# A change to a kernel

A Trainium2 kernel in raw Bass. Each change is traced through the code before it is run; then its result is given, and at the end why.

## The inputs

From the reference program:

~~~python
D_MODEL = 1024
BATCH = 1
SEQ = 256
DEPTH = 2
N_A_LAYERS = DEPTH // 2
N_B_LAYERS = DEPTH - N_A_LAYERS
HEAD_DIM = 64
RWKV_HEADS = D_MODEL // HEAD_DIM
DECAY_LORA = 64
AAA_LORA = 64
GATE_LORA = 160
ATTN_HEADS = D_MODEL // HEAD_DIM
KV_HEADS = 4
GROUP = ATTN_HEADS // KV_HEADS
WINDOW = 128
BLOCK = 128
D_FF = 2816
CONV_WIDTH = 3
RMS_EPS = 1e-6
GN_EPS = 64e-5
NEG_INF = -1e30
N_MIXERS = 2
CHUNK = 128
GMLP_WIDTH = 2 * D_MODEL
GMLP_GROUPS = 8
GMLP_GROUP_DIM = GMLP_WIDTH // GMLP_GROUPS
FOX_HEAD_DIM = 64
FOX_HEADS = D_MODEL // FOX_HEAD_DIM
FOX_WIDTH = FOX_HEADS * FOX_HEAD_DIM
Q_BLOCK = 128
D_FF_2 = 4 * D_MODEL
N_GMLP = (DEPTH + 1) // 2
N_FOX = DEPTH // 2
LN_EPS = 1e-5
_drawn_inputs = setup_inputs
def setup_inputs(seed=0):
    out = dict(first_inputs(seed))
    for name, value in second_inputs(seed + 1).items():
        if name != "x":
            out[name + "_2"] = value
    return out
def setup_inputs(seed=0):
    import zlib
    import numpy as np
    out = dict(_drawn_inputs(seed))
    spreads = {}
    factors = {'w_decay1': 8.0,
     'w_decay2': 8.0,
     'sinks': 5.565,
     'conv_b': 3.408,
     'gmlp_ln_g_2': 8.0,
     'gmlp_ln_b_2': 8.0,
     'fox_q_g_2': 30.947,
     'fox_k_g_2': 33.54,
     'mix_norm_g_2': 5.824,
     'mlp_norm_g_2': 3.805}
    for name, (base, spread) in spreads.items():
        noise = np.random.default_rng([zlib.crc32(name.encode()), seed]).standard_normal(out[name].shape)
        drawn = base * np.exp(spread * noise) if base else spread * noise
        out[name] = __import__('jax').numpy.asarray(drawn.astype(out[name].dtype))
    for name, factor in factors.items():
        out[name] = (out[name] * factor).astype(out[name].dtype)
    return out
~~~

## The kernel

This version passes the check below. Parts that the changes do not touch are left out, as marked.

~~~python
from contextlib import ExitStack
import concourse.bass as bass
from concourse import mybir
ACT = mybir.ActivationFunctionType
ALU = mybir.AluOpType
F32 = mybir.dt.float32
F32R = mybir.dt.float32r
AXX = mybir.AxisListType.X
P = 128
T = 256
NT = T // P
D = 1024
NF = D // P
# ... lines 14 to 18 left out
NPG = 2048 // 256
# ... lines 20 to 28 left out
C_A, C_B, C_G, C_H = 0, 512, 1024, 1536
# ... lines 30 to 32 left out
F_QZ, F_KZ, F_V, F_G, F_WF, F_BF, F_WP = 0, 4096, 8192, 10240, 15776, 15904, 15905
F_CUM, F_T1, F_T2 = 12288, 12544, 12800
G_V, G_W, G_BS, G_LG, G_LB, G_U = 2048, 6144, 7168, 8192, 10240, 12288
def weight_stream(A):
    slots, at = [], {}
# ... lines 38 to 42 left out
        at[name] = len(slots)
# ... lines 44 to 95 left out
def build(nc, A, out):
    slots, at = weight_stream(A)
    special = [n for n, s in enumerate(slots) if s[0] in ("L1A", "L1G", "L2", "G2")]
    def unit0(n):
        return 2 * (n - sum(s < n for s in special))
# ... lines 101 to 103 left out
    with ExitStack() as ctx:
# ... lines 105 to 108 left out
        x_sb = sb("x_sb", [P, NT, D])
        xs = sb("xs", [P, NT, D])
# ... lines 111 to 113 left out
        xn_hi = sb("xn_hi", [P, NF, T], F32R)
        xn_lo = sb("xn_lo", [P, NF, T], F32R)
# ... lines 116 to 125 left out
        stat = sb("stat", [P, 48])
# ... lines 127 to 130 left out
        ps = ctx.enter_context(nc.psum_tensor("ps", [P, 4096], F32))
        def S(off, n=2048):
            return sc_[:, off:off + n]
        def bank(b, n=512, off=0):
            return ps[:, 512 * b + off:512 * b + off + n]
        def acc(tok, half=None, base=0):
            if half is None:
                return ps[:, 512 * base + 1024 * tok:512 * base + 1024 * tok + 1024]
            return bank(base + 2 * tok + half)
# ... lines 140 to 143 left out
        hT = sc_[:, S_H:S_H + NF * (T + 1)].rearrange("p (f t) -> p f t", t=T + 1)
        tg0, tg1 = tg[:, 0, :], tg[:, 1, :]
        k_norm = xs[0:H, 0, P:P + T]
# ... lines 147 to 153 left out
        fqs = stat[:, 40:41]
        YG = S(S_R).rearrange("p (n c) -> p n c", c=D)
# ... lines 156 to 167 left out
            def S(off, n):
                if g < 2:
                    return sc_[:, off:off + n]
                return place[off // 2048][:, off % 2048:off % 2048 + n]
# ... lines 172 to 190 left out
        head_cols = xs[:, 0, 0:P].rearrange("p (f h) -> p f h", h=H)
        head_rows = xs[0:H, 1, :].rearrange("p (f c) -> p f c", c=P)
# ... lines 193 to 206 left out
        lo_done = sem("lo_done")
# ... lines 208 to 217 left out
        x_ready = sem("x_ready")
# ... lines 219 to 223 left out
        xs_done = sem("xs_done")
        tr_done = sem("tr_done")
        hT_done = sem("hT_done")
        xhi_done = sem("xhi_done")
        xlo_done = sem("xlo_done")
# ... lines 229 to 265 left out
        act_done = sem("act_done")
# ... lines 267 to 318 left out
        def kind(n):
            return "D" if slots[n][0] in ("D", "DK") else "U"
        def raw_unit(n, j):
            r = raw[:, n % RAW, :]
            if kind(n) == "D":
                return r[:, 1024 * j:1024 * j + 1024]
            return r.rearrange("p (k c) -> p k c", c=256)[:, :, 128 * j:128 * j + 128]
        def ring_unit(buf, m, n):
            r = buf[:, m % RING, :]
            return r if kind(n) == "D" else r.rearrange("p (k c) -> p k c", c=128)
# ... lines 329 to 353 left out
            return nc.tensor.matmul(o, l, r, start=start, stop=stop, skip_group_check=True)
        def u_unit(pe, m, o, mhi, mlo, i=None, first_split=None, split_done=xlo_done):
# ... lines 356 to 363 stand in the diff
                last = mm(o, wl, mhi[:, k, :], False, k == NF - 1)
            return last.then_inc(unit_done, 1)
        def d_unit(pe, m, lhi, llo, first, final, i=None, base=0):
            u = 0 if i is None else 12 * i
            pe.wait_ge(lo_done, u + m + 1)
            wh, wl = uhi[:, m % RING, :], ulo[:, m % RING, :]
            for tok in range(NT):
                t = slice(P * tok, P * tok + P)
                for half in range(2):
                    c = slice(512 * half, 512 * half + 512)
                    mm(acc(tok, half, base), lhi[:, t], wh[:, c], first, False)
                    mm(acc(tok, half, base), lhi[:, t], wl[:, c], False, False)
                for half in range(2):
                    c = slice(512 * half, 512 * half + 512)
                    last = mm(acc(tok, half, base), llo[:, t], wh[:, c], False, final)
            return last.then_inc(unit_done, 1)
        def d_last_pair(pe, m, lhi, llo, base=0):
            for tok in range(NT):
                t = slice(P * tok, P * tok + P)
                for j in range(2):
                    if tok == 0:
                        pe.wait_ge(lo_done, m + j + 1)
                    wh, wl = uhi[:, (m + j) % RING, :], ulo[:, (m + j) % RING, :]
                    for half in range(2):
                        c = slice(512 * half, 512 * half + 512)
                        mm(acc(tok, half, base), lhi[:, j, t], wh[:, c], False, False)
                        mm(acc(tok, half, base), lhi[:, j, t], wl[:, c], False, False)
                    for half in range(2):
                        c = slice(512 * half, 512 * half + 512)
                        last = mm(acc(tok, half, base), llo[:, j, t], wh[:, c], False, j == 1)
                    if tok == 1:
                        last.then_inc(unit_done, 1)
                    elif j == 1:
                        last.then_inc(tok_ps, 1)
        def d_gemm(pe, name, lhi, llo, nk=NF, base=0, before=None, by_token=False):
            m0 = unit0(at[name])
            for k in range(nk - 2 if by_token else nk):
                if before is not None:
                    before(k)
                d_unit(pe, m0 + k, lhi[:, k, :], llo[:, k, :], k == 0, k == nk - 1, base=base)
            if by_token:
                if before is not None:
                    before(nk - 2)
                d_last_pair(pe, m0 + nk - 2, lhi[:, nk - 2:nk, :], llo[:, nk - 2:nk, :], base)
        block = ctx.enter_context(nc.Block())
        @block.sync
        def _(sp):
            for n in range(NT):
                sp.dma_start(x_sb[:, n, :], A["x"][0][P * n:P * n + P, :]).then_inc(x_in[n], 16)
            def load(n, i=None):
# ... lines 414 to 431 left out
                elif s[0] == "D":
# ... lines 433 to 460 left out
            for n in range(0, at["ffn0"]):
                load(n)
            ffn_stream(at["ffn0"], 2, RAW, 4, 3 * NP1)
# ... lines 464 to 466 left out
            for n in range(at["gv"], at["mlp0"]):
                load(n)
            ffn_stream(at["mlp0"], 1, RAW, 4, 2 * NP2)
# ... lines 470 to 472 left out
            for n, s in enumerate((x_tok, x_ready)):
                sp.wait_ge(s, 8)
                sp.dma_start(out[0][P * n:P * n + P, :], x_sb[:, n, :]).then_inc(out_done, 16)
# ... lines 476 to 479 left out
        def _(pool):
            steps = [0]
            def step(ins):
                steps[0] += 1
                ins.then_inc(pool_step, 1)
                pool.wait_ge(pool_step, steps[0])
            def keep(view, pattern, base, cm, op=ALU.is_ge, fill=0.0):
                step(nc.gpsimd.affine_select(out=view, in_=view, compare_op=op, fill=fill, base=base,
                                             pattern=pattern, channel_multiplier=cm))
            def head_selectors():
                nc.gpsimd.memset(head_cols, 1.0)
                step(nc.gpsimd.memset(head_rows, 1.0))
                for u in range(2):
                    keep(head_cols[64 * u:64 * u + 64], [[-2, NF], [1, H]], -u, 0, ALU.is_equal)
                keep(head_rows.rearrange("p f (u c) -> p f u c", c=HD), [[-2, NF], [-1, 2], [0, HD]], 0, 1,
# ... lines 495 to 537 left out
            pool.wait_ge(tr_done, 4)
# ... lines 539 to 549 left out
            pool.wait_ge(ee_done, 1)
            nc.gpsimd.tensor_tensor(S(S_R), S(S_R), S(S_X), ALU.mult).then_inc(rdec_done, 1)
            pool.wait_ge(x_ready, 1)
# ... lines 553 to 559 stand in the diff
            pool.sem_inc(kz_built, 1)
            step(nc.gpsimd.memset(S(AT_MASK, 384), 0.0))
            for o in (0, 256):
                keep(S(AT_MASK + o, P), [[-1, P]], 0, 1, fill=-1e30)
            keep(S(AT_MASK + 128, P), [[1, P]], -1, -1, fill=-1e30)
            pool.dma_start(S(AT_SINK, H), A["sinks"][0:1, :].to_broadcast([P, H])).then_inc(aux_in, 16)
            pool.sem_inc(mask_done, 1)
            pool.wait_ge(x_ready, 3)
            pool.dma_start(S(G_W, 1024).rearrange("p (g s) -> p g s", s=P),
                           A["gmlp_w_s_2"][0].rearrange("g t s -> t g s")).then_inc(aux_in, 16)
            pool.dma_start(S(G_BS, 1024), A["gmlp_b_s_2"].rearrange("a g t -> a (g t)").to_broadcast([P, 1024]))\
# ... lines 571 to 577 stand in the diff
            bf = A["fox_b_f_2"].rearrange("a (j u) -> u j a", u=2)
            for u in range(2):
                pool.dma_start(S(F_BF, 1)[8 * u:8 * u + 8, :], bf[u], allow_slow_non_contiguous=True)\
                    .then_inc(aux_in, 16)
            pool.wait_ge(aux_in, 16 * 8)
            nc.gpsimd.tensor_copy(S(F_WP, 128).rearrange("p (k u j) -> p k u j", u=2, j=8),
                                  S(F_WF, 128).rearrange("p (k j u) -> p k u j", u=2, j=8)).then_inc(wf_done, 1)
# ... lines 585 to 590 stand in the diff
            step(nc.gpsimd.memset(S(AT_MASK, 384), 0.0))
            for o in (0, 256):
                keep(S(AT_MASK + o, P), [[-1, P]], 0, 1, fill=-3e38)
# ... lines 594 to 599 left out
        def _(pe):
            def transposes(e, src):
                for b in range(4):
                    for f in range(2):
                        for tok in range(NT):
                            c = (2 * b + f) * P
                            last = nc.tensor.transpose(bank(b, P, T * f + P * tok), src[:, tok, c:c + P], ident[:, :])
# ... lines 607 to 614 stand in the diff
                        if tok == 1:
                            last.then_inc(tr_done, 1)
            def proj(name, q0, mhi, mlo, pairs=4, first_split=None, split_done=xlo_done, between=None):
                m0 = unit0(at[name])
                for q in range(pairs):
# ... lines 620 to 623 left out
                    for j in range(2):
                        u_unit(pe, m0 + 2 * q + j, bank(4 + (q0 + q) % 4, T, T * j), mhi, mlo,
                                      first_split=first_split if q == 0 and j == 0 else None,
                                      split_done=split_done)
# ... lines 628 to 632 left out
            def head_sums(sq, b):
                for f in range(NF):
                    last = mm(bank(b, T)[0:H, :], head_cols[:, f, :], sq[:, f, :], f == 0, f == NF - 1)
# ... lines 636 to 646 left out
            proj("r", 0, xn_hi, xn_lo, first_split=0, split_done=rlo_done)
# ... lines 648 to 658 left out
            for j in range(2):
                pe.wait_ge(mix_done, 4 + j)
                for k in range(NF):
                    last = mm(bank(j, T)[64 * j:64 * j + 64, :], l1a[:, 128 * k + 64 * j:128 * k + 64 * j + 64],
                              mixes[j][:, k, :], k == 0, k == NF - 1)
# ... lines 664 to 668 left out
            for c0, c1 in ((0, 128), (128, 160)):
                for k in range(NF):
                    last = mm(bank(2 + c0 // 128, T)[0:c1 - c0, :], l1g[:, 160 * k + c0:160 * k + c1],
                              mixes[0][:, k, :], k == 0, k == NF - 1)
                last.then_inc(lora_ps, 1)
            pe.wait_ge(landed[special[2] % RAW], landed_at(special[2]))
            for j in range(2):
                pe.wait_ge(lora_done, j + 1)
                for q in range(4):
                    pe.wait_ge(proj_done, 8 + 4 * j + q - 3)
                    for t in range(2):
                        f = 2 * q + t
                        hj = slice(64 * j, 64 * j + 64)
# ... lines 682 to 688 left out
            d_gemm(pe, "v", xn_hi, xn_lo)
# ... lines 690 to 692 left out
            for tok in range(NT):
                for f in range(NF):
# ... lines 695 to 707 left out
            def core(quad, g, name):
                k = stage_no[(quad, g, name)]
                jt, c = pair_of(quad, g), quad % 2
                ck = slice(P * c, P * c + P)
# ... lines 712 to 717 left out
                if name in ("sc0", "sc1"):
                    u = int(name[2])
                    h = slice(64 * u, 64 * u + 64)
# ... lines 721 to 726 left out
                else:
# ... lines 728 to 735 left out
                    for u in range(2):
                        hc = slice(HD * (2 * jt + u), HD * (2 * jt + u) + HD)
# ... lines 738 to 742 left out
                        V = xs[:, c, hc]
# ... lines 744 to 776 left out
                        if name in ("y", "rhs") and c == 1:
                            h = slice(64 * u, 64 * u + 64)
# ... lines 779 to 797 left out
            for tok in range(NT):
# ... lines 799 to 801 left out
                    last = mm(o, tg1[0:32, P * tok:P * tok + P], g2[0:32, 1024 + 512 * half:1536 + 512 * half],
                              False, True)
# ... lines 804 to 811 stand in the diff
                    k = 0 if i is None else 2 * i
                    m = m0 if p == 0 else m0 + 4 + 6 * (p - 1) if p < NP1 - 1 else m0 + 6 * NP1 - 10
                    for part in range(2):
                        if p >= 2:
                            pe.wait_ge(tap_done, 2 * k + 2 * (HP0 + p) - 3 + part)
                        for j in range(2):
                            u_unit(pe, m + 2 * part + j, bank(4 + 2 * (p % 2) + part, T, T * j),
                                   xn_hi, xn_lo, i, split if p == 0 and part == 0 and j == 0 else None)
                def down(q, i=None):
# ... lines 821 to 823 left out
                    if q == NP1 - 1:
                        d_last_pair(pe, m, hid(xm_hi, b), hid(xm_lo, b))
                        return
                    for j in range(2):
                        d_unit(pe, m + j, hid(xm_hi, b)[:, j, :], hid(xm_lo, b)[:, j, :],
# ... lines 829 to 846 left out
            for e in range(4):
                pe.wait_ge(lo_done, m + e + 1)
                pe.wait_ge(xlo_done, 8 * 2 + 2 * e + 2)
                wh, wl = (b[:, (m + e) % RING, :].rearrange("p (k c) -> p k c", c=512) for b in (uhi, ulo))
                for j in range(2):
                    k = 2 * e + j
                    for tok in range(NT):
                        t, o = slice(P * tok, P * tok + P), bank(4 + tok)
                        mm(o, xm_hi[:, k, t], wh[:, j, :], k == 0, False)
                        mm(o, xm_hi[:, k, t], wl[:, j, :], False, False)
                        last = mm(o, xm_lo[:, k, t], wh[:, j, :], False, k == NF - 1)
                last.then_inc(unit_done, 1)
            def swa_keys():
                pe.wait_ge(kdup_done, 2)
                pe.wait_ge(xlo_done, 8 * 4)
# ... lines 862 to 868 left out
            proj("q", 18, xn_hi, xn_lo, first_split=24, between=swa_keys)
            def attention(a, name, q, k, v):
                N0 = 16 * a
                def half_transposes(s):
                    pe.wait_ge(att_on, 2 * a + s + 1)
                    for b in range(2):
                        for f in range(2):
                            for tok in range(NT):
                                c = (4 * s + 2 * b + f) * P
                                last = nc.tensor.transpose(bank(2 * s + b, P, T * f + P * tok), xs[:, tok, c:c + P],
# ... lines 879 to 906 left out
                def before(k):
# ... lines 908 to 911 left out
                d_gemm(pe, name, xn_hi, xn_lo, base=4, before=before, by_token=True)
# ... lines 913 to 917 left out
            attention(0, "ao", lambda h: f3(S(W_Q))[:, h // 2, :], lambda h: swa_kz(h // 4, h % 2),
                      lambda n, h: vv[:, n, 64 * (h // 4):64 * (h // 4) + 64])
# ... lines 920 to 934 stand in the diff
            vg = S(G_V, 4096).rearrange("p (n c) -> p n c", c=2048)
            wst = S(G_W, 1024).rearrange("p (g t) -> p g t", t=P)
            def gate_up(p):
                if p == 2:
                    pe.wait_ge(ws_done, 1)
# ... lines 940 to 952 stand in the diff
                                  wst[:, p, :], True, True)
                last.then_inc(up_ps, 1)
            def gate_down(q):
                pe.wait_ge(hlo_done, HP0 + q + 1)
                if q == 0:
# ... lines 958 to 967 stand in the diff
            spatial(1)
            gate_up(NPG - 1)
            spatial(2)
            spatial(3)
            for q in range(NPG):
                gate_down(q)
                if q + 4 < NPG:
                    spatial(q + 4)
            def mlp(l, split):
                m0, HP0 = unit0(at[f"mlp{l}"]), 2 * NP1 + NPG + l * NP2
                def up(p, i=None):
                    if p >= 3:
                        pe.wait_ge(act_done, (0 if i is None else 3 * i) + HP0 + p - 2)
                    m = m0 if p == 0 else m0 + 2 + 4 * (p - 1) if p < NP2 - 1 else m0 + 4 * NP2 - 8
                    for j in range(2):
                        u_unit(pe, m + j, bank(4 + p % 3, T, T * j), xn_hi, xn_lo, i,
                               split if p == 0 and j == 0 else None)
                def down(q, i=None):
                    pe.wait_ge(hlo_done, (0 if i is None else 3 * i) + HP0 + q + 1)
                    m = m0 + 4 + 4 * q if q < NP2 - 3 else m0 + 4 * NP2 - 6 + 2 * (q - NP2 + 3)
                    if q == NP2 - 1:
                        d_last_pair(pe, m, hid(xm_hi, q % 3), hid(xm_lo, q % 3))
                        return
                    for j in range(2):
                        d_unit(pe, m + j, hid(xm_hi, q % 3)[:, j, :], hid(xm_lo, q % 3)[:, j, :],
# ... lines 993 to 1010 left out
            def forget_logits():
# ... lines 1012 to 1015 left out
                for k in range(NF):
                    last = mm(o, wf[:, k, :], f3(S(F_V))[:, k, :], k == 0, k == NF - 1)
                last.then_inc(flog_ps, 1)
            def head_transposes(which, b0):
                pe.wait_ge(fn_done, 2 * which + 2)
                for b in range(4):
                    for f in range(2):
                        for tok in range(NT):
                            c = (2 * b + f) * P
                            last = nc.tensor.transpose(bank(b0 + b, P, T * f + P * tok), xs[:, tok, c:c + P],
                                                       ident[:, :])
                    last.then_inc(ft_ps, 1)
            def before_fk(k):
                if k == 5:
                    forget_logits()
                pe.wait_ge(xlo_done, 56 + k + 1)
# ... lines 1032 to 1037 left out
            d_gemm(pe, "fk", xn_hi, xn_lo, base=4, before=before_fk)
            pe.wait_ge(flog_ev, 1)
            d_gemm(pe, "fq", xn_hi, xn_lo, before=before_fq)
            pe.wait_ge(fz_done, 8)
            d_gemm(pe, "fg", xn_hi, xn_lo, base=4, before=before_fg)
            pe.wait_ge(fz_done, 16)
            d_gemm(pe, "fv", xn_hi, xn_lo)
# ... lines 1045 to 1047 left out
            fv = S(F_V).rearrange("p (n c) -> p n c", c=D)
# ... lines 1049 to 1053 left out
        def _(act):
            nxt = [0]
            def upto(m):
                while nxt[0] < m:
                    split_hi(act, nxt[0])
                    nxt[0] += 1
            steps = [0]
            def step(ins):
                steps[0] += 1
                ins.then_inc(act_step, 1)
                act.wait_ge(act_step, steps[0])
# ... lines 1065 to 1071 left out
            def rms(n, tok):
                A_(xs[:, tok, :], x_sb[:, tok, :], ACT.Square, accum_out=stat[:, tok:tok + 1]).then_inc(sq_done, 1)
                act.wait_ge(sq_done, NT * n + tok + 1)
                A_(stat[:, 2 + tok:3 + tok], stat[:, tok:tok + 1], ACT.Sqrt, bias=epsc[:, 0:1], scale=1.0 / D)\
                    .then_inc(rms_done, 1)
            def out_rms(k, tok, base):
                n = NT * (NT * k + tok)
                s0, s1, s2 = (stat[:, c + tok:c + tok + 1] for c in (8, 28, 30))
                A_(S(1024 * tok, 512), acc(tok, 0, base), ACT.Square, scale=D ** -0.5, accum_out=s0).then_inc(hsq_done, 1)
# ... lines 1081 to 1083 left out
                A_(S(1024 * tok + 512, 512), acc(tok, 1, base), ACT.Square, scale=D ** -0.5, accum_out=s2)\
                    .then_inc(hsq_done, 1)
                act.wait_ge(hsq_done, n + 2)
                A_(stat[:, 10 + tok:11 + tok], s2, ACT.Sqrt, bias=s1).then_inc(hrms_done, 1)
            def boundary(n, nxt_units, k=None, base=0, then=None):
                warm(ACT.Sqrt)
                if k is not None:
                    act.wait_ge(tok_ps, n)
                    out_rms(k, 0, base)
                    upto(nxt_units + 2)
                    act.wait_ge(unit_done, nxt_units)
                    out_rms(k, 1, base)
                act.wait_ge(x_tok, n)
                rms(n, 0)
                upto(nxt_units + 2)
                act.wait_ge(x_ready, n)
                rms(n, 1)
                if then is not None:
                    warm(then)
            def split_x(s, e, g, dst=xn_hi):
                for b in range(4):
                    act.wait_ge(tr_done, 4 * e + b + 1)
                    if s == 3:
                        act.wait_ge(xlo_done, 8 * 2 + 2 * b + 2)
# ... lines 1108 to 1130 left out
            def ends(name, nk=NF):
# ... lines 1132 to 1139 left out
            for b in range(4):
                act.wait_ge(tr_done, b + 1)
# ... lines 1142 to 1144 left out
            for f in range(NF):
                act.wait_ge(rmix_done, f + 1)
                A_(xn_hi[:, f, :], f3(S(S_MA))[:, f, :], ACT.Copy).then_inc(rhi_done, 1)
# ... lines 1148 to 1154 left out
            proj("k", f3(S(S_K)), squares=f3(S(S_W)), square_cols=V_KK, between=lambda: mixhi(2, S_MA, xn_hi))
# ... lines 1156 to 1176 left out
            for f in range(NF):
# ... lines 1178 to 1190 left out
            for tok in range(NT):
                A_(xs[:, tok, :], acc(tok), ACT.Copy).then_inc(v_done, 1)
# ... lines 1193 to 1214 left out
            for c in range(NT):
                act.wait_ge(yc_done, c + 1)
                A_(S(S_A, 1024), S(S_K, 1024), ACT.Square).then_inc(ysq_done, 1)
                act.wait_ge(yvar_done, c + 1)
                A_(stat[:, 32:48], stat[:, 16:32], ACT.Sqrt, bias=epsc[:, 1:2], scale=1.0 / HD)\
# ... lines 1220 to 1226 stand in the diff
                caf = [S(C_A, 512).rearrange("p (f t) -> p f t", t=T), S(C_B, 512).rearrange("p (f t) -> p f t", t=T)]
                def taps(q, i=None):
# ... lines 1229 to 1237 left out
                def gelu(q, i=None):
                    k, c = (0, 0) if i is None else (4 * i, 4 * i)
                    act.wait_ge(tap_done, k + 2 * (HP0 + q) + 1)
                    for t in range(2):
                        last = A_(S(C_G + T * t, T), caf[0][:, t, :], ACT.Gelu_apprx_tanh,
                                  bias=vec[:, bass.ds(V_CB + 44 * l + 2 * q + t + c, 1)])
                    last.then_inc(act_done, 1)
# ... lines 1245 to 1272 left out
            boundary(2, unit0(at["kvd"]), 1)
            split_x(2, 3, V_KVG, xm_hi)
            split_x(3, 3, V_NORM + 32, xn_hi)
# ... lines 1276 to 1293 left out
            def attention(a, name, fox):
                N0, m0 = 16 * a, unit0(at[name])
                st = S(AT_ST, 160).rearrange("p (h k) -> p h k", k=10)
                def half_hi(s):
                    for b in range(2):
                        act.wait_ge(att_ot, 4 * a + 2 * s + b + 1)
                        f = 4 * s + 2 * b
                        A_(xn_hi[:, f:f + 2, :], f3(bank(2 * s + b)), ACT.Copy).then_inc(att_ohi, 1)
# ... lines 1302 to 1317 left out
            boundary(3, unit0(at["ffn1"]), 2, 4, ACT.Gelu_apprx_tanh)
            split_x(4, 4, V_NORM + 48)
            conv_ffn(1)
            boundary(4, unit0(at["gv"]), 3, then=ACT.Gelu_apprx_tanh)
            split_x(5, 5, V_MIX)
            m = unit0(at["gv"])
            vg = S(G_V, 4096).rearrange("p (n c) -> p n c", c=2048)
            for h in range(2):
# ... lines 1326 to 1332 stand in the diff
            act.wait_ge(gvar_done, 1)
            for tok in range(NT):
                A_(S((C_A, G_U + 2048)[tok], 2048), vg[:, tok, :], ACT.Square, bias=stat[:, 20 + tok:21 + tok],
                   accum_out=stat[:, 22 + tok:23 + tok]).then_inc(gsq_done, 1)
                upto(mu_ + 5 + tok)
            act.wait_ge(gsq_done, 2)
            A_(stat[:, 24:26], stat[:, 22:24], ACT.Sqrt, bias=epsc[:, 2:3], scale=1.0 / 2048).then_inc(gstd_done, 1)
            warm(ACT.Gelu_apprx_tanh)
# ... lines 1341 to 1353 stand in the diff
                    m = m0 + 2 if q == 0 else m0 + 4 * q - (2 if q == NP2 - 1 else 0)
                    act.wait_ge(unit_done, (0 if i is None else 12 * i) + m)
                    if q >= 1 or i is not None:
                        act.wait_ge(prod_done, (0 if i is None else 3 * i) + HP0 + q)
                    A_(S(C_A, 512), bank(4 + q % 3), ACT.Relu).then_inc(act_done, 1)
# ... lines 1359 to 1378 left out
            boundary(5, unit0(at["mlp0"]))
            split_x(6, 6, V_MLP)
            mlp(0)
            boundary(6, unit0(at["fk"]))
            split_x(7, 7, V_MIX + 8)
            mk, mq, mg, mv, mo = (unit0(at[n]) for n in ("fk", "fq", "fg", "fv", "fo"))
            def head_squares(m, base):
                act.wait_ge(unit_done, m + 8)
                for tok in range(NT):
                    A_(S(F_V + D * tok, D), acc(tok, base=base), ACT.Square).then_inc(fsq_done, 1)
# ... lines 1389 to 1423 left out
            for tok in range(NT):
                A_(S(F_G + D * tok, D), acc(tok, base=4), ACT.Sigmoid).then_inc(fgate_done, 1)
# ... lines 1426 to 1429 left out
            A_(S(F_V, D), acc(0), ACT.Copy).then_inc(v_done, 1)
            attention(1, "fo", True)
            boundary(7, unit0(at["mlp1"]))
# ... lines 1433 to 1435 left out
        def _(dve):
            nxt = [0]
            def upto(m):
                while nxt[0] < m:
                    split_lo(dve, nxt[0])
                    nxt[0] += 1
            steps = [0]
            def step(ins):
                steps[0] += 1
                ins.then_inc(dve_step, 1)
                dve.wait_ge(dve_step, steps[0])
                return ins
            TT, TS, STT = nc.vector.tensor_tensor, nc.vector.tensor_scalar, nc.vector.scalar_tensor_tensor
# ... lines 1449 to 1455 left out
            dve.wait_ge(vec_done, 1)
            def norm(n, nxt_units=None):
# ... lines 1458 to 1465 stand in the diff
                for b in range(4):
                    dve.wait_ge(xhi_done, 8 * s + 2 * b + 2)
                    for f in range(2):
                        src, h, l = bank(b, T, T * f), hi[:, 2 * b + f, :].bitcast(F32), lo[:, 2 * b + f, :]
                        if g is None:
                            TT(l, src, h, ALU.subtract).then_inc(xlo_done, 1)
                        else:
                            STT(l, src, col(g + 2 * b + f), h, ALU.mult, ALU.subtract).then_inc(xlo_done, 1)
            def out_norm(n, nxt_units, k, row, loads, base=0):
                dve.wait_ge(gb_in[row], 16 * loads)
                for tok, (s, v) in enumerate(((tok_ps, n), (unit_done, nxt_units))):
                    dve.wait_ge(s, v)
                    TT(xs[:, tok, 512:1024], acc(tok, 1, base), gb[:, row, 512:1024], ALU.mult).then_inc(hg_half, 1)
                    dve.wait_ge(hsq_done, NT * (NT * k + tok) + 1)
                    step(TT(xs[:, tok, 0:512], acc(tok, 0, base), gb[:, row, 0:512], ALU.mult))
                    dve.wait_ge(hrms_done, NT * k + tok + 1)
                    step(nc.vector.reciprocal(stat[:, 12 + tok:13 + tok], stat[:, 10 + tok:11 + tok]))
                    STT(x_sb[:, tok, :], xs[:, tok, :], stat[:, 12 + tok:13 + tok], x_sb[:, tok, :], ALU.mult, ALU.add)\
                        .then_inc((x_tok, x_ready)[tok], 1)
            def add_out(n, nxt_units, base=0):
                for tok, (s, v) in enumerate(((tok_ps, n), (unit_done, nxt_units))):
                    dve.wait_ge(s, v)
                    TT(x_sb[:, tok, :], x_sb[:, tok, :], acc(tok, base=base), ALU.add)\
                        .then_inc((x_tok, x_ready)[tok], 1)
            def proj(name, pairs=4):
                upto(unit0(at[name]) + 2 * pairs + 3)
            def ends(name, nk=NF):
# ... lines 1493 to 1500 left out
            def mix(k, dst, done=None):
                for f in range(NF):
# ... lines 1503 to 1512 left out
            for f in range(NF):
                dve.wait_ge(rhi_done, f + 1)
                TT(xn_lo[:, f, :], f3(S(S_MA))[:, f, :], xn_hi[:, f, :].bitcast(F32), ALU.subtract)\
# ... lines 1516 to 1530 left out
            mixlo(2, S_MA, xn_hi, xn_lo)
# ... lines 1532 to 1537 left out
            TS(rks[:, :, 0], vec[:, V_RK:V_RK + 8], bones[:, 0:1], None, ALU.mult)
            TS(rks[:, :, 1], vec[:, V_RK:V_RK + 8], bones[:, 64:65], None, ALU.mult)
            TS(omka, vec[:, V_KA:V_KA + 8], -1.0, 1.0, ALU.mult, ALU.add)
            upto(19)
            dve.wait_ge(fsum_ps, 1)
            TS(k_norm, bank(3, T)[0:H, :], 1e-24, None, ALU.max).then_inc(ksum_done, 1)
# ... lines 1544 to 1551 left out
            for k in range(2 * NF):
# ... lines 1553 to 1560 left out
            TT(S(S_MA).rearrange("p (k t) -> p k t", t=P), G4,
               sm[:, 48:64].unsqueeze(2).to_broadcast([P, 2 * NF, P]), ALU.subtract).then_inc(dd_done, 1)
# ... lines 1563 to 1617 left out
            for c in range(NT):
                yk, t_, yg = S(S_K, 1024), S(S_A, 1024), YG[:, c, :]
                step(nc.vector.tensor_reduce(stat[:, 16:32], h16(acc(c)), AXX, ALU.add))
                step(TS(stat[:, 16:32], stat[:, 16:32], 1.0 / HD, None, ALU.mult))
                TT(h16(yk), h16(acc(c)), b16(stat[:, 16:32]), ALU.subtract).then_inc(yc_done, 1)
                dve.wait_ge(ysq_done, c + 1)
                nc.vector.tensor_reduce(stat[:, 16:32], h16(t_), AXX, ALU.add).then_inc(yvar_done, 1)
                dve.wait_ge(ystd_done, c + 1)
                step(nc.vector.reciprocal(stat[:, 16:32], stat[:, 32:48]))
                step(TT(h16(yk), h16(yk), b16(stat[:, 16:32]), ALU.mult))
                step(TT(yk, yk, gb[:, 1, :], ALU.mult))
                TT(yk, yk, gb[:, 2, :], ALU.add)
                step(TT(h16(t_), h16(xs[:, c, :]), b16(bon[:, c, :]), ALU.mult))
                step(TT(yk, yk, t_, ALU.add))
                dve.wait_ge(gate_ps, c + 1)
                step(TT(yg, yk, ps[:, 2048 + 1024 * c:3072 + 1024 * c], ALU.mult))
# ... lines 1634 to 1640 stand in the diff
                m0, HP0 = unit0(at[f"ffn{l}"]), l * NP1
                c_ = [S(C_A, 512).rearrange("p (f t) -> p f t", t=T), S(C_B, 512).rearrange("p (f t) -> p f t", t=T)]
                def taps(q, i=None):
# ... lines 1644 to 1655 left out
                def prod(q, i=None):
                    k, c = (0, 0) if i is None else (2 * i, 4 * i)
                    dve.wait_ge(act_done, k + HP0 + q + 1)
# ... lines 1659 to 1689 left out
            out_norm(2, unit0(at["kvd"]), 1, 1, 2)
# ... lines 1691 to 1699 left out
            def attention(a, name, fox):
# ... lines 1701 to 1703 left out
                def normalise(s):
                    dve.wait_ge(att_exp, N0 + 8 * s + 8)
                    dve.wait_ge(att_o, N0 + 8 * s + 8)
                    hs, cs = st[:, 8 * s:8 * s + 8, :], slice(512 * s, 512 * s + 512)
# ... lines 1708 to 1710 left out
                    for n in range(NT):
                        last = TT(xs[:, n, cs].rearrange("p (h i) -> p h i", i=HD),
                                  bank(2 * s + n).rearrange("p (h i) -> p h i", i=HD),
                                  hs[:, :, 6 + n:7 + n].to_broadcast([P, 8, HD]), ALU.mult)
                    if fox:
                        step(last)
                        gate = S(F_G).rearrange("p (n c) -> p n c", c=D)
                        last = TT(xs[:, :, cs], xs[:, :, cs], gate[:, :, cs], ALU.mult)
                    last.then_inc(att_on, 1)
                def half_lo(s):
                    for b in range(2):
                        dve.wait_ge(att_ohi, 4 * a + 2 * s + b + 1)
                        f = 4 * s + 2 * b
                        TT(xn_lo[:, f:f + 2, :], f3(bank(2 * s + b)), xn_hi[:, f:f + 2, :].bitcast(F32),
                           ALU.subtract).then_inc(att_olo, 1)
                for h in range(H + 2):
                    if h < H:
# ... lines 1728 to 1736 left out
                        if fox:
                            TS(st[:, h, 2:4], st[:, h, 0:2], -1.0, None, ALU.mult).then_inc(att_nm, 1)
                        else:
                            TS(st[:, h, 2:4], st[:, h, 0:2], S(AT_SINK, H)[:, h:h + 1], -1.0, ALU.max, ALU.mult)\
# ... lines 1741 to 1760 left out
            out_norm(3, unit0(at["ffn1"]), 2, 0, 2, 4)
# ... lines 1762 to 1764 left out
            out_norm(4, unit0(at["gv"]), 3, 2, 2)
            norm(4, unit0(at["gv"]))
            split_x(5, V_MIX)
            m = unit0(at["gv"])
            upto(m + 19)
# ... lines 1770 to 1776 stand in the diff
            sums = stat[:, 16:20].rearrange("p (n h) -> p n h", h=2)
            step(TT(stat[:, 20:22], sums[:, :, 0], sums[:, :, 1], ALU.add))
            TS(stat[:, 20:22], stat[:, 20:22], -1.0 / 2048, None, ALU.mult).then_inc(gvar_done, 1)
            dve.wait_ge(gvar_done, 1)
            mu_, md, HP0 = unit0(at["gu"]), unit0(at["gd"]), 2 * NP1
            vg = S(G_V, 4096).rearrange("p (n c) -> p n c", c=2048)
            for tok in range(NT):
                upto(mu_ + 4 + tok)
                dve.wait_ge(gsq_done, tok + 1)
                STT(vg[:, tok, :], vg[:, tok, :], stat[:, 20 + tok:21 + tok], S(G_LG, 2048), ALU.add, ALU.mult)\
                    .then_inc(gc_done, 1)
            dve.wait_ge(gstd_done, 1)
            step(nc.vector.reciprocal(stat[:, 26:28], stat[:, 24:26]))
            for tok in range(NT):
                upto(mu_ + 6 + tok)
                dve.wait_ge(gc_done, tok + 1)
# ... lines 1793 to 1809 stand in the diff
                    k = 0 if i is None else 3 * i
                    dve.wait_ge(act_done, k + HP0 + q + 1)
                    if q >= 1 or i is not None:
                        dve.wait_ge(hlo_done, k + HP0 + q)
                    TT(S(C_H, 512), S(C_A, 512), S(C_A, 512), ALU.mult).then_inc(prod_done, 1)
# ... lines 1815 to 1828 left out
            norm(5, unit0(at["mlp0"]))
            split_x(6, V_MLP)
            mlp(0)
            add_out(6, unit0(at["fk"]))
            norm(6, unit0(at["fk"]))
            split_x(7, V_MIX + 8)
            dve.wait_ge(xlo_done, 64)
            TT(S(F_V), xn_hi[:, :, :].bitcast(F32).rearrange("p f t -> p (f t)"),
               xn_lo[:, :, :].bitcast(F32).rearrange("p f t -> p (f t)"), ALU.add).then_inc(xsum_done, 1)
            step(TS(fqs, vec[:, V_FQ:V_FQ + 1], SCALE, None, ALU.mult))
            mk, mq, mg, mv, mo = (unit0(at[n]) for n in ("fk", "fq", "fg", "fv", "fo"))
            def head_norms(which):
                for tok in range(NT):
                    dve.wait_ge(fsq_done, 2 * which + tok + 1)
                    o = 64 * which + 16 * tok
                    nc.vector.tensor_reduce(sm[:, o:o + 16], h16(S(F_V + D * tok, D)), AXX, ALU.add)\
                        .then_inc(fss_done, 1)
            def head_scale(which, base):
# ... lines 1847 to 1851 left out
                for tok in range(NT):
                    TT(h16(xs[:, tok, :]), h16(acc(tok, base=base)), b16(sm[:, o + 16 * tok:o + 16 * tok + 16]),
                       ALU.mult).then_inc(fn_done, 1)
            def head_half(which, b0, dst, g):
                for b in range(4):
                    dve.wait_ge(ft_ps, 4 * which + b + 1)
                    TS(fox_z(dst)[64:128, 2 * b:2 * b + 2, 1, :], f3(bank(b0 + b))[64:128], g[64:128, :], None, ALU.mult)\
# ... lines 1859 to 1872 left out
            step(TS(z, z, -1.0, 0.0, ALU.mult, ALU.max))
# ... lines 1874 to 1881 left out
            copy(S(F_V + D, D), acc(1)).then_inc(v_done, 1)
            attention(1, "fo", True)
            add_out(7, unit0(at["mlp1"]), 4)
# ... lines 1885 to 1887 left out
            add_out(8, len(unit_slot))
# ... lines 1889 to 1908 left out
~~~

## The check

Each version is built for the chip and then run in the instruction-level simulator with its race detector on. The run must end, and the outputs must be finite and agree with the reference within bounds. A version can fail by a data race, a semaphore race, a deadlock, NaN or inf, wrong values, a read of memory that it has not written, or a refusal by the build. The simulator fills memory that was never written with NaN and refuses most reads of bytes that still belong to an earlier tile.

## Change 1, to the kernel above

~~~diff
--- before.py
+++ after.py
@@ -356,8 +356,8 @@
             u = 0 if i is None else 12 * i
             pe.wait_ge(lo_done, u + m + 1)
             for k in range(NF):
-                if first_split is not None and k % 2 == 0:
-                    pe.wait_ge(split_done, first_split + k + 2)
+                if first_split is not None:
+                    pe.wait_ge(split_done, first_split + k + 1)
                 wh, wl = (b[:, m % RING, 128 * k:128 * k + 128] for b in (uhi, ulo))
                 mm(o, wh, mhi[:, k, :], k == 0, False)
                 mm(o, wh, mlo[:, k, :], False, False)
@@ -553,7 +553,7 @@
             row(gb[:, 1, :], g[0, 3:4, :], gb_in[1])
             row(gb[:, 0, :], g[1, 1:2, :], gb_in[0])
             row(gb[:, 2, :], g[1, 3:4, :], gb_in[2])
-            pool.wait_ge(x_ready, 2)
+            pool.wait_ge(tr_done, 4 * 3)
             kz = S(W_KZ).rearrange("p (g u t) -> p g u t", u=2, t=T)
             step(nc.gpsimd.memset(kz[0:64, :, 1, :], 0.0))
             step(nc.gpsimd.memset(kz[64:128, :, 0, :], 0.0))
@@ -571,7 +571,7 @@
                 .then_inc(aux_in, 16)
             pool.dma_start(S(G_LG, 2048), A["gmlp_ln_g_2"][0:1, :].to_broadcast([P, 2048])).then_inc(aux_in, 16)
             pool.dma_start(S(G_LB, 2048), A["gmlp_ln_b_2"][0:1, :].to_broadcast([P, 2048])).then_inc(aux_in, 16)
-            pool.wait_ge(x_ready, 6)
+            pool.wait_ge(tr_done, 4 * 7)
             pool.dma_start(S(F_WF, 128).rearrange("p (k h) -> p k h", h=H),
                            A["fox_w_in_2"][0].rearrange("(k p) c -> p k c", p=P)[:, :, 4096:4112])\
                 .then_inc(aux_in, 16)
@@ -585,6 +585,8 @@
             pool.wait_ge(wf_done, 1)
             qz, kz = fox_z(F_QZ), fox_z(F_KZ)
             for z, fill in ((kz, 0.0), (qz, 1.0)):
+                if fill:
+                    pool.wait_ge(tr_done, 4 * 8)
                 step(nc.gpsimd.memset(z[0:64, :, 1, :], fill))
                 step(nc.gpsimd.memset(z[64:128, :, 0, :], fill))
             pool.sem_inc(kz_built, 1)
@@ -607,8 +609,10 @@
                     last.then_inc(tr_done, 1)
             def norm(n, e):
                 for tok in range(NT):
-                    pe.wait_ge(xs_done, 2 * n + tok + 1)
+                    pe.wait_ge(xs_done, 3 * n + tok + 1)
                     for b in range(4):
+                        if tok == 1 and b == 2:
+                            pe.wait_ge(xs_done, 3 * n + 3)
                         for f in range(2):
                             c = (2 * b + f) * P
                             last = nc.tensor.transpose(bank(b, P, T * f + P * tok), xs[:, tok, c:c + P], ident[:, :])
@@ -804,8 +808,9 @@
                 last.then_inc(gate_ps, 1)
             pe.wait_ge(y_done, 2)
             transposes(1, YG)
-            pe.wait_ge(xlo_done, 8)
-            d_gemm(pe, "o", xn_hi, xn_lo, by_token=True)
+            def before_o(k):
+                pe.wait_ge(xlo_done, 8 if k == NF - 2 else k + 1)
+            d_gemm(pe, "o", xn_hi, xn_lo, base=4, by_token=True, before=before_o)
             def conv_ffn(l, split):
                 m0, HP0 = unit0(at[f"ffn{l}"]), l * NP1
                 def up(p, i=None):
@@ -920,15 +925,16 @@
             norm(3, 4)
             conv_ffn(1, 32)
             norm(4, 5)
-            pe.wait_ge(xlo_done, 8 * 6)
             m = unit0(at["gv"])
             for h in range(2):
                 for k in range(NF):
-                    d_unit(pe, m + 8 * h + k, xn_hi[:, k, :], xn_lo[:, k, :], k == 0, k == NF - 1, base=4 * h)
+                    if h == 0:
+                        pe.wait_ge(xlo_done, 8 * 5 + k + 1)
+                    d_unit(pe, m + 8 * h + k, xn_hi[:, k, :], xn_lo[:, k, :], k == 0, k == NF - 1, base=4 - 4 * h)
             pe.wait_ge(aux_in, 16 * 5)
             pe.wait_ge(gv_done, 2)
             for g in range(NPG):
-                last = nc.tensor.transpose(bank(2 + g // 4, P, P * (g % 4)), S(G_W, 1024)[:, P * g:P * g + P],
+                last = nc.tensor.transpose(bank(6 + g // 4, P, P * (g % 4)), S(G_W, 1024)[:, P * g:P * g + P],
                                            ident[:, :])
             last.then_inc(ws_ps, 1)
             mu_, md, HP0 = unit0(at["gu"]), unit0(at["gd"]), 2 * NP1
@@ -940,13 +946,13 @@
                 if p >= 4:
                     pe.wait_ge(act_done, HP0 + p - 3)
                 for j in range(2):
-                    u_unit(pe, mu_ + 2 * p + j, bank(p % 4, T, T * j), xn_hi, xn_lo)
+                    u_unit(pe, mu_ + 2 * p + j, bank(4 + p % 4, T, T * j), xn_hi, xn_lo)
             def spatial(p):
                 if p == 0:
                     pe.wait_ge(vln_done, 2)
                 if p >= 4:
                     pe.wait_ge(prod_done, HP0 + p - 3)
-                o = bank(4 + p % 4)
+                o = bank(p % 4)
                 for j in range(2):
                     for n in range(NT):
                         last = mm(o[:, T * j + P * n:T * j + P * n + P], vg[:, n, (2 * p + j) * P:(2 * p + j + 1) * P],
@@ -958,10 +964,10 @@
                     pe.wait_ge(act_done, HP0 + NPG)
                 h, l = hid(xm_hi, q % 3), hid(xm_lo, q % 3)
                 if q == NPG - 1:
-                    d_last_pair(pe, md + 2 * q, h, l)
+                    d_last_pair(pe, md + 2 * q, h, l, 4)
                     return
                 for j in range(2):
-                    d_unit(pe, md + 2 * q + j, h[:, j, :], l[:, j, :], q == 0 and j == 0, False)
+                    d_unit(pe, md + 2 * q + j, h[:, j, :], l[:, j, :], q == 0 and j == 0, False, base=4)
             for p in range(NPG - 1):
                 gate_up(p)
             spatial(0)
@@ -1220,7 +1226,7 @@
                     .then_inc(ystd_done, 1)
             split_x(0, 1, None)
             ends("o")
-            boundary(1, unit0(at["ffn0"]), 0, then=ACT.Gelu_apprx_tanh)
+            boundary(1, unit0(at["ffn0"]), 0, 4, ACT.Gelu_apprx_tanh)
             split_x(1, 2, V_NORM + 16)
             def conv_ffn(l):
                 m0, HP0 = unit0(at[f"ffn{l}"]), l * NP1
@@ -1326,7 +1332,7 @@
                 upto(m + 8 * h + 11)
                 act.wait_ge(unit_done, m + 8 * h + 8)
                 for tok in range(NT):
-                    A_(vg[:, tok, 1024 * h:1024 * h + 1024], acc(tok, base=4 * h), ACT.Gelu_apprx_tanh,
+                    A_(vg[:, tok, 1024 * h:1024 * h + 1024], acc(tok, base=4 - 4 * h), ACT.Gelu_apprx_tanh,
                        accum_out=stat[:, 16 + 2 * tok + h:17 + 2 * tok + h]).then_inc(gv_done, 1)
             mu_, md, HP0 = unit0(at["gu"]), unit0(at["gd"]), 2 * NP1
             upto(mu_ + 4)
@@ -1341,13 +1347,18 @@
             for q in range(NPG):
                 upto(mu_ + 2 * q + 5)
                 act.wait_ge(unit_done, mu_ + 2 * q + 2)
-                A_(S(G_U + 512 * q, 512), bank(q % 4), ACT.Gelu_apprx_tanh).then_inc(act_done, 1)
-            for q in range(NPG):
+                A_(S(G_U + 512 * q, 512), bank(4 + q % 4), ACT.Gelu_apprx_tanh).then_inc(act_done, 1)
+            def gate_hi(q):
                 act.wait_ge(prod_done, HP0 + q + 1)
                 if q >= 3:
                     act.wait_ge(unit_done, md + 2 * q - 4)
                 A_(hid(xm_hi, q % 3), S(C_H, 512).rearrange("p (f t) -> p f t", t=T), ACT.Copy).then_inc(hhi_done, 1)
-                upto(md + (2 * q + 5 if q < NPG - 1 else 2 * NPG + 1))
+            gate_hi(0)
+            gate_hi(1)
+            for q in range(NPG):
+                upto(md + min(2 * q + 5, 2 * NPG + 1))
+                if q + 2 < NPG:
+                    gate_hi(q + 2)
             def mlp(l):
                 m0, HP0 = unit0(at[f"mlp{l}"]), 2 * NP1 + NPG + l * NP2
                 def relu(q, i=None):
@@ -1458,8 +1469,8 @@
                 for tok in range(NT):
                     dve.wait_ge(rms_done, NT * n + tok + 1)
                     step(nc.vector.reciprocal(stat[:, 4 + tok:5 + tok], stat[:, 2 + tok:3 + tok]))
-                    TS(xs[:, tok, :], x_sb[:, tok, :], stat[:, 4 + tok:5 + tok], None, ALU.mult)\
-                        .then_inc(xs_done, 1)
+                    for c in ((slice(0, D),), (slice(0, D // 2), slice(D // 2, D)))[tok]:
+                        TS(xs[:, tok, c], x_sb[:, tok, c], stat[:, 4 + tok:5 + tok], None, ALU.mult).then_inc(xs_done, 1)
                 if nxt_units is not None:
                     upto(nxt_units + 2)
             def split_x(s, g, hi=xn_hi, lo=xn_lo):
@@ -1634,7 +1645,7 @@
                 dve.sem_inc(y_done, 1)
             split_x(0, None)
             ends("o")
-            out_norm(1, unit0(at["ffn0"]), 0, 0, 1)
+            out_norm(1, unit0(at["ffn0"]), 0, 0, 1, 4)
             norm(1, unit0(at["ffn0"]))
             split_x(1, V_NORM + 16)
             def conv_ffn(l):
@@ -1770,7 +1781,7 @@
             dve.wait_ge(ws_ps, 1)
             for b in range(2):
                 last = TT(S(G_W + 512 * b, 512).rearrange("p (g t) -> p g t", t=P),
-                          bank(2 + b).rearrange("p (g t) -> p g t", t=P),
+                          bank(6 + b).rearrange("p (g t) -> p g t", t=P),
                           maskSC[:, 0:1, :].to_broadcast([P, 4, P]), ALU.mult)
             last.then_inc(ws_done, 1)
             dve.wait_ge(gv_done, 4)
@@ -1793,17 +1804,23 @@
                 STT(vg[:, tok, :], vg[:, tok, :], stat[:, 26 + tok:27 + tok], S(G_LB, 2048), ALU.mult, ALU.add)\
                     .then_inc(vln_done, 1)
             upto(md + 1)
-            for q in range(NPG):
+            def gate(q):
                 dve.wait_ge(act_done, HP0 + q + 1)
                 dve.wait_ge(up_ps, q + 1)
                 if q >= 1:
                     dve.wait_ge(hlo_done, HP0 + q)
-                step(TT(S(C_A, 512).rearrange("p (k t) -> p k t", t=P), bank(4 + q % 4).rearrange("p (k t) -> p k t", t=P),
+                step(TT(S(C_A, 512).rearrange("p (k t) -> p k t", t=P), bank(q % 4).rearrange("p (k t) -> p k t", t=P),
                         S(G_BS + P * q, P).unsqueeze(1).to_broadcast([P, 4, P]), ALU.add))
                 TT(S(C_H, 512), S(C_A, 512), S(G_U + 512 * q, 512), ALU.mult).then_inc(prod_done, 1)
                 hid_lo(HP0 + q, q % 3, 0)
-                upto(md + (2 * q + 5 if q < NPG - 1 else 2 * NPG + 1))
-            add_out(5, unit0(at["mlp0"]))
+            gate(0)
+            upto(md + 3)
+            gate(1)
+            for q in range(NPG):
+                upto(md + min(2 * q + 5, 2 * NPG + 1))
+                if q + 2 < NPG:
+                    gate(q + 2)
+            add_out(5, unit0(at["mlp0"]), 4)
             def mlp(l):
                 m0, HP0 = unit0(at[f"mlp{l}"]), 2 * NP1 + NPG + l * NP2
                 def square(q, i=None):
~~~

### Trace

1. Hunks in order.
 - `u_unit`: per-k wait `first_split + k + 1`.
 - Pool: W_KZ memsets gated by `tr_done` 12, was `x_ready` 2.
 - Pool: F_WF/F_BF loads gated by `tr_done` 28, was `x_ready` 6.
 - Pool: `tr_done` 32 before the qz fill only.
 - PE `norm`: `xs_done` now 3 per norm; DVE `norm` splits token 1 in halves.
 - `o`: `before_o`, base 4 (banks 4-7); ACT `boundary(1, …, 0, 4, …)`, DVE `out_norm(1, …, 4)`.
 - gv: h=0 to banks 4-7, h=1 to banks 0-3, xlo waits per k; ACT follows.
 - G_W transposes and the mask TT in banks 6-7; `gate_up` 4-7, `spatial` 0-3, `gate_down`/`add_out(5)` base 4.
 - ACT/DVE: `gate_hi`/`gate` run two ahead of the unit splits.

2. `u_unit`. Does k=0 read an unfinished operand at `first_split + 1`? `split_x` on DVE gives one `xlo_done` per f in order, and each follows `dve.wait_ge(xhi_done, 8 * s + 2 * b + 2)`, so count f+1 implies both hi and lo of f. Last trip: `first_split + 8`, the old last value. The matmuls write banks 4-7 while ACT/DVE still read banks 0-3 of the transposes. For `r`, `rlo_done` comes from a per-f loop; the increment line is left out, but the old final target was also 8.

3. `tr_done` numbering. Each `transposes`/`norm` adds 4: e=0 reaches 4, `transposes(1, YG)` 8, norm(1,2) 12, norm(3,4) 20, norm(4,5) 24, norm(5,6) 28, norm(6,7) 32. Only PE increments it, so no wait can be met by a foreign increment.

4. W_KZ at `tr_done` 12. Can an RWKV reader still be live? The pool already passed `x_ready` 1, posted by DVE after `out_norm(1)`, itself behind ACT's `hrms_done`; PE's YG transposes are earlier on PE and feed that chain. What runs concurrently is conv_ffn(0), whose printed scratch is C_A, C_B, C_G, C_H, that is sc_ 0-2048, along with `out_rms` on the same 0-2048. W_KZ's offset is in a left-out line. AT_MASK and AT_SINK also move earlier. AT_MASK must coexist with F_QZ 0-4096, F_KZ to 8192, F_V to 10240 and F_G to 12288 in the second attention, so it lies clear of 0-2048. Nothing printed puts W_KZ there either, but no printed line closes it.

5. F_WF at `tr_done` 28. 15776 lies inside G_U 12288-16384. Last reader: `TT(S(C_H, 512), S(C_A, 512), S(G_U + 512 * q, 512)…)` for q=7, before `add_out(5)` on DVE, then norm(5)'s `xs_done`, then PE's transposes, then 28. Closed. The shared `aux_in`: PE's wait for 80 counts AT_SINK, G_W, G_BS, G_LG, G_LB; the sixth DMA is issued only after `tr_done` 28, which PE posts past that wait. It cannot fill the count early.

6. kz zero fill (4096-8192) during mlp0 overlays G_V, G_W and G_BS. Their last readers are PE `spatial` (its `up_ps` was consumed) and DVE `gate(7)`, both before 28. mlp0 touches C_A and C_H only in the printed lines. The qz fill (0-4096) does overlap C_A; `if fill:` is true for 1.0, and 32 comes after `add_out(6)`, which needs all of mlp0. Closed; the second AT_MASK memset follows it.

7. `xs_done`. n=0: tok 0 waits 1, tok 1 waits 2, and b=2 waits 3. DVE posts 1 (whole token 0), 2 (columns 0-511), 3 (512-1023). b=0,1 read columns 0-511, b=2,3 read 512-1023. n=1: 4, 5, 6. Matches. No other printed waiter uses `xs_done`.

8. `o` on banks 4-7. These held the gates read by `step(TT(yg, yk, ps[:, 2048 + …]))`; PE waits `y_done` 2 after both. `before_o` runs for k=0..5 with targets 1..6, and `before(nk - 2)`=before(6) waits 8, covering both units of the last pair. `d_last_pair` receives base. ACT and DVE read `acc(tok, half, base)` with 4: `out_norm(n, nxt_units, k, row, loads, base)` gets (1, …, 0, 0, 1, 4), and `boundary` gets k=0, base=4. conv_ffn(0) `up` reuses banks 4-7 after norm(1,2), hence after both readers finished.

9. gv. h=0: waits 41..48, banks 4-7, last read by ffn1 taps before `x_ready` 4. h=1 starts with 48 already seen, so the reads of banks 0-3 are over. ACT's `base=4 - 4 * h` agrees. `gv_done` 2 means banks 4-7 were drained, so transposes into 6-7 are safe; DVE's mask reads 6-7 while ACT reads 0-3. `gate_up` 0 and 1 use banks 4 and 5, and p=2 waits `ws_done` before bank 6. p=4 reuses bank 4 at `act_done` HP0+1, after ACT gelu 0.

10. `spatial(0)` into bank 0 waits `vln_done` 2; DVE had `gv_done` 4 first, so banks 0-3 are drained. `spatial(4)` waits `prod_done` HP0+1, after the TT reading bank 0. `gate_down(0)` into 4-7 waits `act_done` HP0+8. `add_out(5, …, 4)` matches.

11. Does the two-ahead schedule deadlock? RING's value is left out; 4 is used here, so splitting unit n needs unit n-4 done.
 - DVE: gate(0), `upto(md+3)` (units md+1, md+2; these need gate-up units only), gate(1). Spatial 0-3 precede gate_down on PE. ACT: gate_hi(0), gate_hi(1); its unit splits already reach md+3 (mu_+19).
 - q=0: units md+3, md+4 need unit md, in gate_down(0): hlo HP0+1 and units md, md+1 ready. ACT's splits precede gate_hi(2), so DVE's gate(2) meets no cycle.
 - q=2: gate(4) needs up_ps 5, spatial(4), issued after gate_down(0) with `prod_done` HP0+1 posted. gate_hi(4) needs `unit_done` md+4, gate_down(1), whose hlo HP0+2 and units md+2, md+3 are ready.
 - q=5: units to md+14, gate(7) needs spatial(7), after gate_down(3). gate_hi(7) needs md+10.
 - q=6: `upto(md+17)`, as in the old loop; it needs unit md+12 of gate_down(6). q=7 adds none.
 A ring of 3 only asks for the second unit of the same gate_down, equally ready.

12. Reuse of C_H and slots: gate(q) waits `hlo_done` HP0+q, from DVE's own hid_lo, whose body is left out; its lo needs ACT's hi. Slot q%3 is protected by `unit_done` md+2q-4, exactly after gate_down(q-3). Unchanged by the reorder.

13. Forecast: no fault follows from the printed lines. The riskiest access is the early W_KZ memset, ordered after RWKV by `x_ready` 1 but resting on an unseen offset; the tightest printed one, F_WF inside G_U, is closed by `pool.wait_ge(tr_done, 4 * 7)`. The version is expected to pass.

Verdict before the run: it passes the check (chance of passing: 77 in 100).

### Result

The version passed the check. It also gave the right result on a Trainium2 chip.

## Why change 1 passed

A near version failed with a data race:

~~~text
PsumBankConflict: PSUM bank conflict (core 0): PE WRITE(ps) and the earlier DVE READ(ps) both use PSUM bank 0, partitions 0-31, and nothing orders them: the earlier instruction is DVE instruction #338 and engine PE is only synchronized with DVE instructions through #337.
Prior Instruction I-11762 : DVE TensorTensor out=[dt.float32r@xn_lo_set+256:[[2048, 128], [1, 256]]] in=[dt.float32@ps_set+256:[[4096, 128], [1, 256]], dt.float32@xn_hi_set+256:[[2048, 128], [1, 256]]] op=AluOpType.subtract  update:S[xlo_done]++1
[cut]
~~~

From that version to this one (the hunks that bear on the fault; 7 others are left out):

~~~diff
--- before.py
+++ after.py
@@ -811,5 +811,5 @@
             def before_o(k):
                 pe.wait_ge(xlo_done, 8 if k == NF - 2 else k + 1)
-            d_gemm(pe, "o", xn_hi, xn_lo, by_token=True, before=before_o)
+            d_gemm(pe, "o", xn_hi, xn_lo, base=4, by_token=True, before=before_o)
             def conv_ffn(l, split):
                 m0, HP0 = unit0(at[f"ffn{l}"]), l * NP1
@@ -931,9 +931,9 @@
                     if h == 0:
                         pe.wait_ge(xlo_done, 8 * 5 + k + 1)
-                    d_unit(pe, m + 8 * h + k, xn_hi[:, k, :], xn_lo[:, k, :], k == 0, k == NF - 1, base=4 * h)
+                    d_unit(pe, m + 8 * h + k, xn_hi[:, k, :], xn_lo[:, k, :], k == 0, k == NF - 1, base=4 - 4 * h)
             pe.wait_ge(aux_in, 16 * 5)
             pe.wait_ge(gv_done, 2)
             for g in range(NPG):
-                last = nc.tensor.transpose(bank(2 + g // 4, P, P * (g % 4)), S(G_W, 1024)[:, P * g:P * g + P],
+                last = nc.tensor.transpose(bank(6 + g // 4, P, P * (g % 4)), S(G_W, 1024)[:, P * g:P * g + P],
                                            ident[:, :])
             last.then_inc(ws_ps, 1)
@@ -1227,5 +1227,5 @@
             split_x(0, 1, None)
             ends("o")
-            boundary(1, unit0(at["ffn0"]), 0, then=ACT.Gelu_apprx_tanh)
+            boundary(1, unit0(at["ffn0"]), 0, 4, ACT.Gelu_apprx_tanh)
             split_x(1, 2, V_NORM + 16)
             def conv_ffn(l):
@@ -1333,5 +1333,5 @@
                 act.wait_ge(unit_done, m + 8 * h + 8)
                 for tok in range(NT):
-                    A_(vg[:, tok, 1024 * h:1024 * h + 1024], acc(tok, base=4 * h), ACT.Gelu_apprx_tanh,
+                    A_(vg[:, tok, 1024 * h:1024 * h + 1024], acc(tok, base=4 - 4 * h), ACT.Gelu_apprx_tanh,
                        accum_out=stat[:, 16 + 2 * tok + h:17 + 2 * tok + h]).then_inc(gv_done, 1)
             mu_, md, HP0 = unit0(at["gu"]), unit0(at["gd"]), 2 * NP1
@@ -1646,5 +1646,5 @@
             split_x(0, None)
             ends("o")
-            out_norm(1, unit0(at["ffn0"]), 0, 0, 1)
+            out_norm(1, unit0(at["ffn0"]), 0, 0, 1, 4)
             norm(1, unit0(at["ffn0"]))
             split_x(1, V_NORM + 16)
~~~

The change starts the "o" matmuls before the split of the transposed YG is complete. `before_o` lets k=0 go at `xlo_done` 1, while DVE's `split_x(0, None)` still reads `bank(b, T, T * f)` in banks 0-3 for later f. `base=4` in `d_gemm(pe, "o", …)` keeps this right: the accumulators take banks 4-7, and `boundary(1, unit0(at["ffn0"]), 0, 4, …)` and `out_norm(1, …, 1, 4)` follow them there. Banks 4-7 are free because PE waits `y_done` 2, after DVE's reads of `ps[:, 2048 + 1024 * c:…]`.

The near version has the same waits with base 0. The message's DVE read is `ps_set+256`, a TensorTensor subtract that increments `xlo_done`: the f=1 half of bank 0. PE is synchronized only through #337, likely the f=0 subtract, so the colliding PE write is likely a k=0 matmul into `acc(0, 0)`, bank 0. The old wait for 8 had covered all of those reads.

The deciding rule comes from the message and the Trainium skill's PSUM page: a TensorE write and a VectorE read of one bank and quadrant must be ordered, even at different addresses. gv, with waits from 41, would meet the same hazard at base 0; `base=4 - 4 * h` avoids it (not run separately).

The trace in hindsight. The forecast was right. Step 8 decided it for "o": it cleared banks 4-7 through `y_done` and matched the base of every reader. It left out why base 4 is needed, namely that `split_x(0, None)` still reads banks 0-3; steps 2 and 9 state that overlap only for `u_unit` and gv. Step 4 rested on the unseen W_KZ offset, step 11 on a guessed RING of 4, and steps 2 and 12 partly on left-out lines. The pass settles the W_KZ and deadlock doubts for the simulated run, and the chip result was right too.

To carry over. When a wait for a whole PSUM split is loosened to one wait per tile, check that the matmuls let through early write banks that the split no longer reads, and that every reader of the accumulators moves with them.
